# A change to a kernel

A Trainium2 kernel in raw Bass for eight cores. Each change is traced through the code before it is run; then its result is given, and at the end why.

## The inputs

From the reference program:

~~~python
D_MODEL = 2048
BATCH = 4
SEQ = 2048
DEPTH = 1
DEC_BATCH = 128
DEC_SEQ = 4
PAST_LEN = 16384
SSM_WIDTH = D_MODEL // 2
SSM_HEADDIM = 64
SSM_HEADS = SSM_WIDTH // SSM_HEADDIM
SSM_GROUPS = 2
SSM_REP = SSM_HEADS // SSM_GROUPS
D_STATE = 128
CONV_WIDTH = 4
CONV_DIM = SSM_WIDTH + 2 * SSM_GROUPS * D_STATE
SSD_CHUNK = 128
ATT_WIDTH = D_MODEL - SSM_WIDTH
HEAD_DIM = 64
ATT_HEADS = ATT_WIDTH // HEAD_DIM
KV_HEADS = 2
KV_REP = ATT_HEADS // KV_HEADS
WINDOW = 128
ROT_DIM = HEAD_DIM // 4
ROPE_THETA = 500000.0
MIX_WIDTH = SSM_WIDTH + ATT_WIDTH
IN_DIM = SSM_WIDTH + CONV_DIM + SSM_HEADS + ATT_WIDTH + 2 * KV_HEADS * HEAD_DIM
N_MEM = 256
X_HEADS = 4
X_HEAD_DIM = 128
X_WIDTH = X_HEADS * X_HEAD_DIM
D_FF = -(-8 * D_MODEL // (3 * 256)) * 256
EPS = 1e-5
def setup_inputs(seed: int = 0) -> dict:
    key = jax.random.key(seed)
    ks = jax.random.split(key, 30)
    L = DEPTH
    n_buf = min(WINDOW, PAST_LEN)
    def nrm(k, shape, scale):
        return jax.random.normal(k, shape, jnp.float32) * scale
    def gain(k, shape):
        return 1.0 + 0.05 * jax.random.normal(k, shape, jnp.float32)
    dt0 = jnp.exp(jax.random.uniform(ks[13], (L, SSM_HEADS), jnp.float32,
                                     minval=math.log(1e-3), maxval=math.log(1e-1)))
    dt_bias = dt0 + jnp.log(-jnp.expm1(-dt0))
    a_log = jnp.log(jax.random.uniform(ks[14], (L, SSM_HEADS), jnp.float32, minval=1.0, maxval=16.0))
    return {
        'x_prompt': nrm(ks[0], (BATCH, SEQ, D_MODEL), 1.0),
        'x_sample': nrm(ks[1], (DEC_BATCH, DEC_SEQ, D_MODEL), 1.0),
        'mem_prompt': nrm(ks[2], (BATCH, N_MEM, D_MODEL), 1.0),
        'state_ssm': nrm(ks[3], (L, DEC_BATCH, SSM_HEADS, SSM_HEADDIM, D_STATE), 0.5),
        'state_conv': nrm(ks[4], (L, DEC_BATCH, CONV_WIDTH - 1, CONV_DIM), 1.0),
        'cache_swa_k': nrm(ks[5], (L, DEC_BATCH, n_buf, KV_HEADS, HEAD_DIM), 1.0),
        'cache_swa_v': nrm(ks[6], (L, DEC_BATCH, n_buf, KV_HEADS, HEAD_DIM), 1.0),
        'cache_mem_k': nrm(ks[7], (L, DEC_BATCH, N_MEM, X_HEADS, X_HEAD_DIM), 1.0),
        'cache_mem_v': nrm(ks[8], (L, DEC_BATCH, N_MEM, X_HEADS, X_HEAD_DIM), 1.0),
        'norm_mix': gain(ks[9], (L, D_MODEL)),
        'w_in': nrm(ks[10], (L, D_MODEL, IN_DIM), D_MODEL ** -0.5),
        'conv_w': nrm(ks[11], (L, CONV_WIDTH, CONV_DIM), CONV_WIDTH ** -0.5),
        'conv_b': nrm(ks[12], (L, CONV_DIM), 0.02),
        'dt_bias': dt_bias,
        'a_log': a_log,
        'd_skip': gain(ks[15], (L, SSM_HEADS)),
        'gate_norm': gain(ks[16], (L, SSM_WIDTH)),
        'sinks': nrm(ks[17], (L, ATT_HEADS), 0.5),
        'w_out': nrm(ks[18], (L, MIX_WIDTH, D_MODEL), MIX_WIDTH ** -0.5),
        'norm_mem': gain(ks[19], (L, D_MODEL)),
        'norm_x': gain(ks[20], (L, D_MODEL)),
        'w_xq': nrm(ks[21], (L, D_MODEL, X_WIDTH), D_MODEL ** -0.5),
        'w_xk': nrm(ks[22], (L, D_MODEL, X_WIDTH), D_MODEL ** -0.5),
        'w_xv': nrm(ks[23], (L, D_MODEL, X_WIDTH), D_MODEL ** -0.5),
        'w_xo': nrm(ks[24], (L, X_WIDTH, D_MODEL), X_WIDTH ** -0.5),
        'norm_ffn': gain(ks[25], (L, D_MODEL)),
        'w_gate': nrm(ks[26], (L, D_MODEL, D_FF), D_MODEL ** -0.5),
        'w_up': nrm(ks[27], (L, D_MODEL, D_FF), D_MODEL ** -0.5),
        'w_down': nrm(ks[28], (L, D_FF, D_MODEL), D_FF ** -0.5),
        'norm_final': gain(ks[29], (D_MODEL,)),
    }
~~~

## The kernel

This version passes the check below. Parts that the changes do not touch are left out, as marked.

~~~python
import math
import numpy as np
import concourse.bass as bass
import concourse.mybir as mybir
F32 = mybir.dt.float32
BF16 = mybir.dt.bfloat16
AF = mybir.ActivationFunctionType
ALU = mybir.AluOpType
D = 2048
NK = 16
SEQ = 2048
HALF = 1024
# ... lines 13 to 18 left out
COL_Z, COL_XBC, COL_DT, COL_Q, COL_K, COL_V = 0, 1024, 2560, 2576, 3600, 3728
IN_DIM = 3856
C_ID, C_TRI, C_U, C_ONES, C_TRI4, C_U4, C_BLK4, C_OH, C_MC = 0, 128, 256, 384, 512, 576, 640, 704, 720
NCONST = 724
# ... lines 23 to 26 left out
class Marks:
# ... lines 28 to 34 left out
    def sem(self, name):
# ... lines 36 to 39 left out
    def sig(self, name, *idx, by=1):
        s = self.sem(name)
        self.count[name] += by
        self.marks[(name,) + idx] = self.count[name]
        self.latest[name.split('.')[0]] = (s, self.count[name])
        return s, by
    def at(self, name, *idx):
        s = self.sem(name)
        if self.table is None:
            return s, 1
        return s, self.table[(name,) + idx]
    def last(self, engine):
        return self.latest[engine]
    def total(self, name):
        return self.sem(name), self.count[name]
# ... lines 55 to 67 left out
class Place:
# ... lines 69 to 81 left out
    def ring(self, name, k, shape, dtype):
        return [self.put("%s_%d" % (name, i), shape, dtype) for i in range(k)]
# ... lines 84 to 87 left out
ALL = (0, 1, 2, 3, 4, 5, 6, 7)
LO = (0, 1, 2, 3)
HI = (4, 5, 6, 7)
GROUPS = ((0, 512), (512, 512), (HALF, TS))
def build(table):
# ... lines 93 to 95 left out
    at, sig, last = E.at, E.sig, E.last
    pe, act, dve, pool, sp = nc.tensor, nc.scalar, nc.vector, nc.gpsimd, nc.sync
    def din(name, shape):
        return nc.dram_tensor(name, list(shape), F32, kind="ExternalInput").ap()
    def dout(name, shape):
        return nc.dram_tensor(name, list(shape), F32, kind="ExternalOutput").ap()
    xo = din("xo", [HALF, D])
    xpv = din("xpv", [HALF, D])
    xs = din("xs", [TS, D])
    mem = din("mem", [256, D])
    sssm = din("sssm", [NSB, 128, 1024])
    sconv = din("sconv", [128, 12 * 48])
    ck = din("ck", [NSB, 128, 128])
    cv = din("cv", [NSB, 128, 128])
    ckt = din("ckt", [128, NSB, 128])
    cmk = din("cmk", [NSB, 128, 1024])
    cmv = din("cmv", [NSB, 256, 512])
    consts = din("consts", [128, NCONST])
    selbd = din("selbd", [128, 1024])
    pc = din("pc", [128, NPC])
    nrm = din("nrm", [128, 64])
    convw = din("convw", [128, 60])
    hv = din("hv", [4, 16])
# ... lines 119 to 125 stand in the diff
    w_xq = din("w_xq", [128, NK, 512])
    w_xk = din("w_xk", [128, NK, 512])
    w_xv = din("w_xv", [128, NK, 512])
    w_xo = din("w_xo", [128, 4, D])
    w_gate = din("w_gate", [22, 128, NK, 256])
    w_up = din("w_up", [22, 128, NK, 256])
    w_down = din("w_down", [128, 44 * D])
# ... lines 133 to 149 left out
    M = Place(nc, SBUF_LO, SBUF_HI)
    cst = M.put("cst", [128, NCONST], F32)
# ... lines 152 to 154 left out
    hvs = M.put("hvs", [128, 4, 16], F32)
# ... lines 156 to 168 left out
    gn = M.put("gn", [128, 1024], F32)
# ... lines 170 to 180 left out
    identf, tri, Um = cst[:, C_ID:C_ID + 128], cst[:, C_TRI:C_TRI + 128], cst[:, C_U:C_U + 128]
    onesf, one_col = cst[:, C_ONES:C_ONES + 128], cst[:, C_ONES:C_ONES + 1]
    tri4, U4, blk4 = cst[0:TS, C_TRI4:C_TRI4 + 64], cst[0:TS, C_U4:C_U4 + 64], cst[0:TS, C_BLK4:C_BLK4 + 64]
    onehot, maskc = cst[0:TS, C_OH:C_OH + 16], cst[:, C_MC:C_MC + 4]
    dtb, dskip, flag = hvs[:, 0, :], hvs[:, 2, :], pcs[:, 160:161]
    T_AT = SBUF_HI - NK * TALL * 2
    hT = Place(nc, T_AT, SBUF_HI).put("hT", [128, NK, TALL], BF16)
    mixT = Place(nc, T_AT, SBUF_HI).put("mixT", [128, NK, TALL], BF16)
    R0 = M.top
# ... lines 190 to 196 stand in the diff
    xin = A.ring("xin", 2, [128, D], F32)
    xn = A.ring("xn", 2, [128, D], BF16)
    XP_AT = A.top
    xs_p = A.put("xs_p", [128, 8, 1024], BF16)
    XP_END = A.top
    Bt_p = A.put("Bt_p", [128, 8, 256], BF16)
    xw_p = A.put("xw_p", [128, 1024], BF16)
    dt_p = A.put("dt_p", [128, 8, 16], F32)
    dtA_p = A.put("dtA_p", [128, 8, 16], F32)
    kvp = A.put("kvp", [128, 2, 128], F32)
    kbp = A.put("kbp", [128, 128], BF16)
    cbuf = A.ring("cbuf", 2, [128, 3 + 512], F32)
    cacc = A.ring("cacc", 2, [128, 512], F32)
    xcb = A.ring("xcb", 2, [128, 512], BF16)
    och = A.put("och", [128, 12, 3], F32)
    ta = A.put("ta", [128, 128], F32)
# ... lines 213 to 218 stand in the diff
    xs_t = X.put("xs_t", [128, 9, 1024], BF16)
    Bt = X.put("Bt", [128, 9, 256], BF16)
    BT = X.put("BT", [128, 2, TALL], BF16)
    CT = X.put("CT", [128, 2, TALL], BF16)
    Q = Place(nc, XI_AT, XP_AT)
    kvt = Q.ring("kvt", 2, [128, 2, 128], F32)
    kbb = Q.ring("kbb", 2, [128, 128], BF16)
    sct = Q.put("sct", [128, 12, 48], F32)
    sch = Q.put("sch", [128, 12, 48], F32)
    cbs = Q.ring("cbs", 4, [128, 16, 7], F32)
    accs = Q.ring("accs", 4, [128, 16, 4], F32)
    sxc = Q.ring("sxc", 4, [128, TS], BF16)
    wz = [Place(nc, W_AT + 16384 * (1 + i), DK_AT).put("wz_%d" % i, [128, NK, 512], BF16) for i in range(2)]
    wq = [Place(nc, a, a + 16384).put("wq_%d" % i, [128, NK, 512], BF16) for i, a in enumerate((XP_AT, W_AT))]
# ... lines 233 to 235 left out
    Pp = S1.ring("Pp", 2, [128, 4, 128], BF16)
    YA_AT = S1.top
    yA = S1.ring("yA", 2, [128, 1024], F32)
# ... lines 239 to 242 left out
    Po = S1.ring("Po", 2, [128, 4, 128], BF16)
    S2 = Place(nc, XP_END, T_AT)
    xdt = S2.ring("xdt", 2, [128, 1024], BF16)
    xw = S2.put("xw", [128, 1024], BF16)
    hbf = S2.put("hbf", [128, 1024], BF16)
    ov = S2.ring("ov", 2, [128, 4, 65], F32)
    zs = S2.put("zs", [128, 1024], BF16)
    qbf = S2.ring("qbf", 2, [128, 512], BF16)
    qT = S2.ring("qT", 2, [128, 8, 128], BF16)
# ... lines 252 to 287 left out
    xin4 = C1.ring("xin4", 4, [128, 512], F32)
    C2 = Place(nc, W_AT + 32768, R_AT)
    xn1 = C2.ring("xn1", 2, [128, D], BF16)
    SG_AT = C2.top
    sg = C2.ring("sg", 2, [128, 512], F32)
    SG_END = C2.top
    PTs = C2.ring("PTs", 2, [128, 4, 2, 4], BF16)
    h2T, h3T = mixT, mixT
    mkvf = Place(nc, SG_AT, SG_END).ring("mkvf", 2, [128, 512], F32)
    memT = Place(nc, OX_AT, XR_AT).put("memT", [128, NK, 256], BF16)
    xin1 = Place(nc, XR_AT, W_AT).put("xin1", [128, D], F32)
    C3 = Place(nc, XR_AT, W_AT)
    PT = C3.ring("PT", 2, [128, 2, 512], BF16)
    rden = C3.ring("rden", 2, [128, 512], F32)
# ... lines 302 to 308 left out
    wgu = [F.put("w%s_%d" % (nm, i), [128, NK, 256], BF16) for i in range(2) for nm in ("g", "u")]
# ... lines 310 to 312 left out
    wd = G.ring("wd", 2, [128, 10, 256], BF16)
# ... lines 314 to 316 left out
    WB = {
        'dk': (wdk, w_dk), 'x0': (wxb[0], w_xbc[0]), 'x1': (wxb[1], w_xbc[1]), 'x2': (wxb[2], w_xbc[2]),
        'z0': (wz[0], w_z[0]), 'z1': (wz[1], w_z[1]), 'q0': (wq[0], w_q[0]), 'q1': (wq[1], w_q[1]),
        'wo0': (wblk[0], w_out[0]), 'wo1': (wblk[1], w_out[1]), 'wo2': (wblk[2], w_out[2]), 'wo3': (wblk[0], w_out[3]),
        'xk': (wblk[2], w_xk), 'xv': (wblk[0], w_xv), 'xq': (wblk[1], w_xq),
# ... lines 322 to 327 stand in the diff
        return WSEM[name], name
    ORDER = [(g, cc) for cs in (range(4), range(4, 8), range(8, 10)) for g in (0, 1) for cc in cs]
    NP = len(ORDER)
# ... lines 331 to 336 stand in the diff
        if i == 7:
            return kvo[:, 0, :], kvo[:, 1, :]
        if i == 8:
# ... lines 340 to 344 left out
        g, cc = ORDER[n]
# ... lines 346 to 356 left out
    NORM = {
# ... lines 358 to 365 left out
    def xn_of(tag, t):
        return xn[t % 2] if tag == 'in' else xn1[XN.index((tag, t)) % 2]
# ... lines 368 to 370 left out
    FR = (0, 1, 2, 3, 4, 5)
    R6 = (2, 3, 4, 5, 6, 7)
    RD, RS, RV, RL = (0, 1), (2, 3), (4, 5), (6, 7)
    def pe_bank(ring, key, freed):
        b, old = B.take(ring, key, freed)
        if old is not None:
            pe.wait_ge(*at(*old))
        return b
    def pe_acc(out, lhs, rhs, n=NK):
# ... lines 380 to 382 left out
    def ks(ap):
        return [ap[:, k] for k in range(ap.shape[1])]
    def pe_norm(tag, t, ring=ALL):
        rows = NORM[tag][t][0]
        src = xn_of(tag, t)
        pe.wait_ge(*at('act.xn', tag, t))
        for half in range(2):
            b = pe_bank(ring, ('ntr', tag, t, half), ('dve.nT', tag, t, half))
            pt = bankb(b).rearrange("p (k t) -> p k t", k=8)
            for k in range(8):
                kk = half * 8 + k
                i = pe.transpose(pt[:, k, 0:rows], src[0:rows, kk * 128:(kk + 1) * 128], identb[0:rows, 0:rows])
            i.then_inc(*sig('pe.ntr', tag, t, half))
    def pe_dt(tag, src, tiles):
        b = pe_bank(FR, ('dt', tag), ('dve.dt', 'dta', tag))
        for j, i in enumerate(tiles):
            rows = trows(i)
            m = pe_acc(bank(b)[0:rows, j * 16:j * 16 + 16], ks(src[:, :, i * 128:i * 128 + rows]), ks(wdk[:, :, 0:16]))
        m.then_inc(*sig('pe.dt', tag))
    def pe_kv(i):
        src = hTp[:, :, 896:1024] if i == 9 else own(i)
        rows = 128 if i == 9 else trows(i)
        b = pe_bank(FR, ('kv', i), ('act.kv', 'vf', i))
        pe_acc(bank(b)[0:rows, 0:256], ks(src), ks(wdk[:, :, 16:272])).then_inc(*sig('pe.kvp', 'kv', i))
    def pe_ktr(i):
        rows = 128 if i == 9 else trows(i)
# ... lines 409 to 426 stand in the diff
        g, cc = ORDER[n]
        if cc >= 10:
            return
        pe.wait_ge(*at('act.xc', n))
        b = pe_bank(FR, ('xtr', n), ('dve.xst', n))
        src = xc_of(n)
        for t in range(4):
            i = pe.transpose(bankb(b)[:, t * 128:(t + 1) * 128], src[:, t * 128:(t + 1) * 128], identb)
        i.then_inc(*sig('pe.xtr', n))
    def pe_xtrs(cc):
        pe.wait_ge(*at('act.sxc', cc))
        b = pe_bank(FR, ('xtrs', cc), ('dve.xss', cc))
        pe.transpose(bankb(b)[0:TS, 0:128], sxc_of(cc), identb).then_inc(*sig('pe.xtrs', cc))
    def pe_steps(tag, dtA, n, rows, tri_m, ones_m, ring):
        pe.wait_ge(*at('dve.dt', 'dtA', tag))
        b = pe_bank(ring, ('cs', tag), ('act.tot', tag))
# ... lines 443 to 451 left out
            m = pe.matmul(bank(6 + g), lhsT=Bt_p[:, c, g * 128:(g + 1) * 128], rhs=xw_p[:, g * 512:(g + 1) * 512],
                          start=(c == 0), stop=(c == 7))
        m.then_inc(*sig('pe.su', 'p', c))
# ... lines 455 to 480 stand in the diff
                pe_ktr(9)
            if m == 2:
                pe_steps('p', dtA_p.rearrange("p a b -> p (a b)"), 8, 128, tri, onesf, FR)
            if 5 <= m < 13:
                pe_psum_state(m - 5)
            if m > 0 and m % 8 == 7:
                for c4 in range(4):
                    pe_xs(cc - 3 + c4)
# ... lines 489 to 497 left out
            if m == 13:
                pe_steps('o', dtA_o[:, 0:8, :].rearrange("p a b -> p (a b)"), 8, 128, tri, onesf, FR)
            if m == 14:
                pe_steps('s', dtA_o[0:TS, 8, :], 1, TS, tri4, blk4, FR)
        pe_xtrs(8)
        pe_xtrs(9)
    def pe_q(i, h, part):
        rows = trows(i)
# ... lines 506 to 510 left out
        for k in range(8 * part, 8 * part + 8):
            m = pe.matmul(o, lhsT=own(i)[:, k], rhs=wq[h][:, k], start=(k == 0), stop=(k == NK - 1))
# ... lines 513 to 515 left out
        rows = trows(i)
# ... lines 517 to 526 left out
        rows = trows(i)
# ... lines 528 to 708 left out
    def pe_outproj():
        pe.wait_ge(*at('act.mx', 8))
        pe.wait_ge(*at('act.swa', 'am', 8))
        for blk in range(4):
            wb = wslot('wo%d' % blk)
            pe.wait_ge(*at(*wsem('wo%d' % blk)))
            for j, i in enumerate(T3 if blk == 3 else range(9)):
                rows = trows(i)
                b = pe_bank(ALL, ('wo', blk, i), ('dve.x1', blk, i))
                pe_acc(bank(b)[0:rows], ks(mixT[:, :, i * 128:i * 128 + rows]), ks(wb)).then_inc(*sig('pe.wo', blk, i))
# ... lines 719 to 722 left out
    def pe_memkv():
        pe.wait_ge(*at('dve.nT', 'mem', 1, 1))
        pe.wait_ge(*at(*wsem('xk')))
        for h in range(4):
            b = pe_bank(ALL, ('mkT', h), ('act.mem', 'mkT', h))
            pe_acc(bank(b)[:, 0:256], ks(wslot('xk')[:, :, h * 128:(h + 1) * 128]), ks(memT)).then_inc(*sig('pe.mem', 'mkT', h))
        for (nm, isv) in (('xk', 0), ('xv', 1)):
            pe.wait_ge(*at(*wsem(nm)))
            for mt in range(2):
                b = pe_bank(ALL, ('mkv', isv, mt), ('act.mem', 'mkv', isv, mt))
                pe_acc(bank(b), ks(memT[:, :, mt * 128:(mt + 1) * 128]), ks(wslot(nm))).then_inc(*sig('pe.mem', 'mkv', isv, mt))
    def pe_xq():
        wb = wslot('xq')
        pe.wait_ge(*at(*wsem('xq')))
        for gi in (2, 0, 1):
            g0, gsz = GROUPS[gi]
            pe.wait_ge(*at('dve.nT', 'x', (3, 7, 8)[gi], 1))
            for h in range(4):
                b = pe_bank(ALL, ('xq', h, gi), ('act.xq', h, gi))
                pe_acc(bank(b)[:, 0:gsz], ks(wb[:, :, h * 128:(h + 1) * 128]),
                       ks(h2T[:, :, g0:g0 + gsz])).then_inc(*sig('pe.xq', h, gi))
# ... lines 744 to 801 left out
        rows = trows(i)
# ... lines 803 to 821 left out
    def pe_ffn():
        n = 0
        m = 0
        for fb, nf in enumerate(FB):
            for blk in range(nf // 2):
                pe.wait_ge(*at('wg%d' % (n % 2), n))
                pe.wait_ge(*at('wu%d' % (n % 2), n))
                for c2 in range(2):
                    for gi, (g0, gsz) in enumerate(GROUPS):
                        if n == 0 and c2 == 0:
                            if gi == 2:
                                pe_norm('ffn', 8)
                            pe.wait_ge(*at('dve.nT', 'ffn', (3, 7, 8)[gi], 1))
                        b = pe_bank(ALL, ('fg', n, c2, gi), ('act.sg', n, c2, gi))
                        pe_acc(bank(b)[:, 0:gsz], ks(wg[n % 2][:, :, c2 * 128:(c2 + 1) * 128]),
                               ks(h3T[:, :, g0:g0 + gsz])).then_inc(*sig('pe.ffn', 'fg', n, c2, gi))
                        b = pe_bank(ALL, ('fu', n, c2, gi), ('dve.aT', n, c2, gi))
                        pe_acc(bank(b)[:, 0:gsz], ks(wu[n % 2][:, :, c2 * 128:(c2 + 1) * 128]),
                               ks(h3T[:, :, g0:g0 + gsz])).then_inc(*sig('pe.ffn', 'fu', n, c2, gi))
# ... lines 841 to 858 left out
        for q in range(2):
            b = pe_bank(ALL, ('fl', 8, q), ('dve.x4', 8, q))
            for c in range(4):
                mm = pe_acc(bank(b)[:, c * TS:(c + 1) * TS], ks(wdl[:, 2 + 2 * q + c // 2, :, c % 2 * 128:c % 2 * 128 + 128]),
                            ks(aT[:, 0:8, HALF:TALL]), 8)
# ... lines 864 to 889 left out
        pe_ffn()
    def act_norm_a(tag, t):
        rows, src = NORM[tag][t][0:2]
# ... lines 893 to 901 stand in the diff
                       bias=eps_t[0:rows]).then_inc(*sig('act.std', tag, t))
# ... lines 903 to 908 stand in the diff
        t1, t2 = ta[0:rows, 0:n * 16], tb[0:rows, 0:n * 16]
        act.wait_ge(*at('dve.dt', 'dta', tag))
        act.activation(out=t2, in_=t1, func=AF.Abs).then_inc(*sig('act.step'))
# ... lines 912 to 915 left out
    def act_xb(n):
        cc = ORDER[n][1]
        b = bank(B.of[('xb', n)])
        act.wait_ge(*at('pe.xb', n))
# ... lines 920 to 925 left out
        act.activation(out=cacc[n % 2], in_=b, func=AF.Identity, scale=cw[:, cc, 3:4],
                       bias=cw[:, cc, 4:5]).then_inc(*sig('act.tap', n))
    def act_xc(n):
        g, cc = ORDER[n]
# ... lines 930 to 963 left out
        rows = 128 if i == 9 else trows(i)
# ... lines 965 to 969 left out
        act.activation(out=kf[0:rows], in_=b[0:rows, 0:128], func=AF.Copy).then_inc(*sig('act.kv', 'kf', i))
        act.activation(out=vf[0:rows], in_=b[0:rows, 128:256], func=AF.Copy).then_inc(*sig('act.kv', 'vf', i))
    def act_front():
# ... lines 973 to 983 stand in the diff
        act.wait_ge(*at('cst2', 'all'))
        for n in range(NX):
            g, cc = ORDER[n]
# ... lines 987 to 994 left out
            if m >= 8 and m % 8 == 0:
                for c4 in range(4):
                    act_cbs(cc - 4 + c4)
            if m == 10:
                act_dt('o', 128, 8)
            if 11 <= m < 20:
                act_kv(m - 11)
# ... lines 1002 to 1010 stand in the diff
                act_steps_b('p', 8, 128, 0)
            if m >= 8 and m % 8 == 1:
                for c4 in range(4):
                    act_sxc((m // 8 - 1) * 4 + c4)
# ... lines 1015 to 1021 left out
            if n == 4:
                act.activation(out=a_neg, in_=hvs[:, 1, :], func=AF.Exp).then_inc(*sig('act.step', 'aexp'))
                act.activation(out=esink, in_=hvs[:, 3, :], func=AF.Exp).then_inc(*sig('act.step', 'esink'))
            if n - 1 in NA:
                act_norm_b('in', NA[n - 1])
            if n in NA:
                act_norm_a('in', NA[n])
        for c4 in range(8, 12):
            act_cbs(c4)
        act_xc(NX - 1)
        for c4 in range(8, 12):
            act_sxc(c4)
    def act_z(c, h):
        rows = trows(c)
# ... lines 1036 to 1040 left out
    def act_qc(i, h):
        rows = trows(i)
# ... lines 1043 to 1045 left out
        else:
            act.wait_ge(*at('pool.halo', NX - 1))
# ... lines 1048 to 1060 left out
        for nm, dst in (('sp', Pp), ('so', Po)):
# ... lines 1062 to 1140 left out
    def act_sample_swa():
# ... lines 1142 to 1150 left out
        for nm, dst in (('oc', oc_sb), ('dc', dc_sb), ('on', on_sb), ('dn', dn_sb)):
            for g in range(2):
                act.wait_ge(*at('pe.sw', nm, g))
                act.activation(out=dst[:, g * 512:(g + 1) * 512], in_=bank(B.of[(nm, g)])[0:64], func=AF.Copy).then_inc(*sig('act.sw', nm, g))
# ... lines 1155 to 1158 left out
    def act_norm(tag, t):
        n = XN.index((tag, t))
        if tag == 'x':
            act.wait_ge(*at('dve.x1', 3, t))
        elif tag == 'mem':
            act.wait_ge(*at('mem', t))
        else:
            act.wait_ge(*at('dve.x2', t, 3))
        if n >= 2:
            act.wait_ge(*at('pe.ntr', *XN[n - 2], 1))
# ... lines 1169 to 1260 left out
    def dve_rstd(tag, t):
        rows = NORM[tag][t][0] if tag != 'fin' else trows(TF[t])
        s4 = t % 4
        dve.wait_ge(*at('act.std', tag, t))
        dve.reciprocal(out=nst[0:rows, 8 + s4:9 + s4], in_=nst[0:rows, 4 + s4:5 + s4]).then_inc(*sig('dve.rstd', tag, t))
    def dve_nT(tag, t):
        rows, _, wi, dst, c0 = NORM[tag][t]
        for half in range(2):
            dve.wait_ge(*at('pe.ntr', tag, t, half))
            tt(dst[:, half * 8:half * 8 + 8, c0:c0 + rows],
               bankb(B.of[('ntr', tag, t, half)]).rearrange("p (k t) -> p k t", k=8)[:, :, 0:rows],
               bc(nrms[:, wi, half * 8:half * 8 + 8].unsqueeze(2), [128, 8, rows]), ALU.mult, 'dve.nT', tag, t, half)
# ... lines 1273 to 1289 left out
    def dve_kv(i):
        rows = 128 if i == 9 else trows(i)
        kf, vf = kv_dst(i)
        k3 = heads(kf[0:rows], 2)
        x1, x2 = k3[:, :, 0:8], k3[:, :, 8:16]
# ... lines 1295 to 1308 left out
        dve.tensor_copy(out=kbb_of(i)[0:rows], in_=kf[0:rows]).then_inc(*sig('dve.kv', 'kb', i))
# ... lines 1310 to 1312 left out
        rows = 128 if i == 9 else trows(i)
        dve.wait_ge(*at('pe.kvp', 'ktr', i))
        dve.tensor_copy(out=kT[:, kcol(i):kcol(i) + rows], in_=bankb(B.of[('ktr', i)])[:, 0:rows]).then_inc(*sig('dve.kv', 'kT', i))
    def dve_conv(n):
        cc = ORDER[n][1]
        cb, acc = cbuf[n % 2], cacc[n % 2]
        dve.wait_ge(*at('pool.h1', n))
        dve.wait_ge(*at('act.tap', n))
# ... lines 1321 to 1325 left out
    def dve_convs(c0):
        for k in range(4):
            for cc in range(c0, c0 + 4):
                src, acc = cbs[cc % 4], accs[cc % 4]
# ... lines 1330 to 1341 left out
        g, cc = ORDER[n]
# ... lines 1343 to 1369 left out
    def dve_xw(tag, c):
        rows = trows(c)
        src, dst = (xs_p, xw_p) if tag == 'p' else (xs_t, xw)
# ... lines 1373 to 1375 left out
        tt(heads(dst[0:rows], 16), heads(src[0:rows, c, :], 16), bc(wend[0:rows, c, :].unsqueeze(2), [rows, 16, 64]), ALU.mult,
           'dve.xw', tag, c)
    def dve_front():
# ... lines 1379 to 1389 stand in the diff
            if n >= 3:
                dve_xst(n - 3)
            if m == 0:
# ... lines 1393 to 1418 left out
                dve_steps_a('o', 8, 128, 0)
            if m == 16:
                dve_steps_b('o', 8, 128, 0, dt_o[:, 0:8, :])
# ... lines 1422 to 1436 stand in the diff
                dve_xw('p', m - 4)
            if n == 5:
                dve.wait_ge(*at('act.step', 'aexp'))
                dve.tensor_scalar(out=a_neg, in0=a_neg, scalar1=-1.0, scalar2=None, op0=ALU.mult).then_inc(*sig('dve.step'))
                dve.tensor_copy(out=onesb, in_=onesf).then_inc(*sig('dve.step'))
            if n == 6:
                for dst, src in ((bown, tri), (bprev, Um)):
                    dve.tensor_scalar(out=dst, in0=src, scalar1=32768.0, scalar2=-32768.0, op0=ALU.mult,
# ... lines 1445 to 1453 left out
        dve_xst(NX - 3)
# ... lines 1455 to 1457 left out
    def dve_rope_q(i, h):
        rows = trows(i)
        b = bank(B.of[('q', h, i)])[0:rows].rearrange("p (n d) -> p n d", n=8)
        x1, x2 = b[:, :, 0:8], b[:, :, 8:16]
# ... lines 1462 to 1467 left out
        tt(v[0], x1, c, ALU.mult)
        tt(v[1], x2, s, ALU.mult)
# ... lines 1470 to 1475 left out
        rows = trows(i)
# ... lines 1477 to 1507 left out
    def dve_yz(c, rows):
        ya = yA[c % 2][0:rows]
        dve.wait_ge(*at('pool.ssd', 'yA', c))
# ... lines 1511 to 1516 stand in the diff
        for g in range(2):
            sl = slice(g * 512, (g + 1) * 512)
            dve.scalar_tensor_tensor(out=ymix[0:rows, sl], in0=yA[c % 2][0:rows, sl], scalar=g4[0:rows, 4 + g:5 + g],
                                     in1=gn[0:rows, sl], op0=ALU.mult, op1=ALU.mult).then_inc(*sig('dve.ymix', c, g))
# ... lines 1521 to 1617 left out
    def dve_outproj():
        for s in range(NSB - NH, NSB):
            dve.wait_ge(*at('hs%d' % (s % NH), s))
        dve.wait_ge(*at('kvout', 'all'))
# ... lines 1622 to 1659 left out
        rows = trows(i)
# ... lines 1661 to 1708 left out
    def dve_final():
# ... lines 1710 to 1718 left out
        for p in range(10):
# ... lines 1720 to 1730 left out
            if p >= 1:
# ... lines 1732 to 1734 left out
                dve_rstd('fin', p - 1)
# ... lines 1736 to 1747 left out
        dve_final()
    def load_w(name):
        dst = wslot(name)
# ... lines 1751 to 1756 stand in the diff
        pool.tensor_tensor(out=out, in0=in0, in1=in1, op=op).then_inc(*sig(*mark))
    def pool_h1(n):
        g, cc = ORDER[n]
# ... lines 1760 to 1772 left out
        g, cc = ORDER[n]
# ... lines 1774 to 1791 left out
        rows = trows(c)
# ... lines 1793 to 1797 left out
        rows = trows(c)
# ... lines 1799 to 1805 left out
        rows = trows(c)
# ... lines 1807 to 1810 left out
    def pool_ya(c):
        rows = trows(c)
        ya = yA[c % 2][0:rows]
        pool.wait_ge(*at('pool.ssd', 'yB', c))
        pool.wait_ge(*at('dve.yd', c, 1))
# ... lines 1816 to 1823 stand in the diff
            cc = ORDER[n][1]
            pool_h1(n)
            if m > 0 and m % 8 == 7:
                for c4 in range(4):
                    pool_cbs(cc - 3 + c4)
            pool_h2(n)
            if m > 0 and m % 8 == 7:
                for c4 in range(4):
                    pool_sch(cc - 3 + c4)
            if n == 4:
                load_w('dk')
                load_w('x2')
            if m == 8:
                pool.wait_ge(*at('pe.xs', 3))
                load_w('q1')
            if m == 13:
                pool.wait_ge(*at('pe.su', 'p', 7))
                load_w('q0')
            if m == 16:
                pool.wait_ge(*at('pe.xs', 7))
                load_w('z0')
        pool.wait_ge(*at('pe.xs', 11))
        load_w('z1')
# ... lines 1847 to 1866 left out
    def load_cm(s):
        pool.dma_start(out=mkb[s % 4], in_=cmk[s].rearrange("d (h m) -> d h m", h=4)).then_inc(*sig('mk%d' % (s % 4), s, by=16))
        pool.dma_start(out=mvb[s % 4], in_=cmv[s].rearrange("(mt m) c -> m mt c", m=128)).then_inc(*sig('mv%d' % (s % 4), s, by=16))
    def load_gu(n):
        for k0 in range(0, NK, 4):
            pool.dma_start(out=wg[n % 2][:, k0:k0 + 4], in_=w_gate[n, :, k0:k0 + 4]).then_inc(*sig('wg%d' % (n % 2), n, by=16))
        for k0 in range(0, NK, 4):
            pool.dma_start(out=wu[n % 2][:, k0:k0 + 4], in_=w_up[n, :, k0:k0 + 4]).then_inc(*sig('wu%d' % (n % 2), n, by=16))
    def pool_program():
# ... lines 1876 to 1879 left out
        pool.dma_start(out=kcT, in_=ckt).then_inc(*sig('kct', by=16))
        pool.dma_start(out=vc_b, in_=cv.rearrange("b j c -> j b c")).then_inc(*sig('vcb', by=16))
# ... lines 1882 to 1900 left out
        for cb in range(4):
            pool.dma_start(out=wbo[:, :, cb * 512:(cb + 1) * 512], in_=w_xo[:, :, cb * 512:(cb + 1) * 512]).then_inc(*sig('wxo', by=16))
# ... lines 1903 to 1917 left out
        for nf in FB:
# ... lines 1919 to 1924 left out
            for cb in range(8 if f0 < 36 else 2):
# ... lines 1926 to 1928 left out
                for fq in range(0, nf, 5):
                    fe = min(nf, fq + 5)
                    pool.dma_start(out=wd[m % 2][:, fq:fe, :], in_=w_down[:, d0 + fq * 256:d0 + fe * 256].rearrange("p (f n) -> p f n", n=256)).then_inc(*sig('wd%d' % (m % 2), m, by=16))
# ... lines 1932 to 1934 left out
        for cb in range(2, 8):
            d0 = 36 * D + cb * 8 * 256
            pool.dma_start(out=wdl[:, cb - 2], in_=w_down[:, d0:d0 + 2048].rearrange("p (f n) -> p f n", n=256)).then_inc(*sig('wl%d' % min(cb - 2, 2), cb, by=16))
    def sp_program():
        def load_x(t):
            rows = NORM['in'][t][0]
            src = xpv[t * 128:(t + 1) * 128, :] if t < 8 else (xo[(t - 8) * 128:(t - 7) * 128, :] if t < 16 else xs)
            if t >= 6:
                sp.wait_ge(*at('act.xn', 'in', t - 6 if t < 8 else t - 2))
            sp.dma_start(out=xin[xslot(t)][0:rows], in_=src).then_inc(*sig('x%d' % xslot(t), t, by=16))
        sp.dma_start(out=cst, in_=consts).then_inc(*sig('cst', by=16))
# ... lines 1946 to 1951 stand in the diff
        sp.wait_ge(*at('pool.sch', 11))
        sp.dma_start(out=s_conv.rearrange("p (a b) -> p a b", a=12), in_=sch).then_inc(*sig('scv', by=16))
        sp.wait_ge(*at('pool.halo', NX - 1))
        sp.dma_start(out=o_conv.rearrange("p (a b) -> p a b", a=12), in_=och).then_inc(*sig('ocv', by=16))
        sp.wait_ge(*at('dve.kv', 'krope', 8))
        sp.wait_ge(*at('act.kv', 'vf', 8))
        sp.dma_start(out=o_k, in_=kvo[:, 0, :]).then_inc(*sig('kvout', by=16))
        sp.dma_start(out=o_v, in_=kvo[:, 1, :]).then_inc(*sig('kvout', by=16))
        for l in range(4):
            sp.dma_start(out=s_k[:, 124 + l, :], in_=kvo[l:TS:4, 2, :]).then_inc(*sig('kvout', by=16))
            sp.dma_start(out=s_v[:, 124 + l, :], in_=kvo[l:TS:4, 3, :]).then_inc(*sig('kvout', *(('all',) if l == 3 else ()), by=16))
        sp.dma_start(out=s_k[:, 0:124, :], in_=ck[:, 4:128, :]).then_inc(*sig('kvold', by=16))
        sp.dma_start(out=s_v[:, 0:124, :], in_=cv[:, 4:128, :]).then_inc(*sig('kvold', by=16))
        sp.wait_ge(*at('pe.q', 0, 8))
        sp.dma_start(out=selb, in_=selbd.rearrange("p (b t) -> p b t", b=16)).then_inc(*sig('selb', by=16))
        sp.wait_ge(*at('pe.z', 1, 8))
        for s in range(NH):
            sp.dma_start(out=h0f[s], in_=sssm[s]).then_inc(*sig('h0f%d' % s, s, by=16))
        sp.wait_ge(*at('dve.st', 'o', 7, 1))
        sp.dma_start(out=o_ssm, in_=state).then_inc(*sig('ossm', by=16))
        for s in range(NSB):
            sp.wait_ge(*at('dve.sm', 'hn', s, 1))
            sp.dma_start(out=s_ssm[s], in_=h0f[s % NH]).then_inc(*sig('hs%d' % (s % NH), s, by=16))
            if 1 <= s <= NSB - NH:
                sp.wait_ge(*at('hs%d' % ((s - 1) % NH), s - 1))
                sp.dma_start(out=h0f[(s - 1) % NH], in_=sssm[s - 1 + NH]).then_inc(*sig('h0f%d' % ((s - 1) % NH), s - 1 + NH, by=16))
# ... lines 1978 to 1980 left out
        for n, (blk, i) in enumerate(tiles):
            rows = trows(i)
            if n >= 4:
                sp.wait_ge(*at('dve.x1', *tiles[n - 4]))
            src = xo[i * 128:(i + 1) * 128, blk * 512:(blk + 1) * 512] if i < 8 else xs[:, blk * 512:(blk + 1) * 512]
            sp.dma_start(out=xin4[n % 4][0:rows], in_=src).then_inc(*sig('x%d' % (2 + n % 4), 'r', n, by=16))
        for t in T3[5:]:
            sp.wait_ge(*at('dve.x1', 3, t))
        for mt in range(2):
            if mt == 1:
                sp.wait_ge(*at('act.xn', 'mem', 0))
            sp.dma_start(out=xin1, in_=mem[mt * 128:(mt + 1) * 128, :]).then_inc(*sig('mem', mt, by=16))
        for isv in range(2):
            for mt in range(2):
                sp.wait_ge(*at('act.mem', 'mkv', isv, mt))
                sp.dma_start(out=(o_mv if isv else o_mk)[mt * 128:(mt + 1) * 128, :], in_=mkvf[mt]).then_inc(*sig('mko%d' % mt, 2 * isv + mt, by=16))
        sp.wait_ge(*at('pe.ffn', 'fu', 21, 1, 2))
        sp.dma_start(out=nfb, in_=nfin.partition_broadcast(128)).then_inc(*sig('nfb', by=16))
        for p, t in enumerate(TF):
            rows = trows(t)
            sp.wait_ge(*at('dve.yt', p))
            sp.dma_start(out=y[t * 128:(t + 1) * 128, :] if t < 8 else ys, in_=resid[0:rows, t, :]).then_inc(*sig('yo', t, by=16))
# ... lines 2003 to 2032 left out
def make_selb():
    selb = (np.arange(64)[None, :] // 4 == np.arange(16)[:, None])
    return np.ascontiguousarray(np.broadcast_to(selb.reshape(1, 1024), (128, 1024)).astype(np.float32))
# ... lines 2036 to 2049 left out
def block_weights(inp):
    def kb(w, n):
        k, m = w.shape
        return np.ascontiguousarray(w.reshape(k // 128, 128, m // n, n).transpose(2, 1, 0, 3))
    def g(name):
        return np.asarray(inp[name][0], dtype=np.float32)
    w = g('w_in')
    cols = [COL_Q + a + o + i for a in (0, 256) for o in (0, 512) for i in range(256)]
    dk = np.concatenate([w[:, COL_DT:COL_DT + 16], w[:, COL_K:COL_K + 256]], 1)
    wd = g('w_down').reshape(44, 128, 8, 256)
    parts, f0 = [], 0
# ... lines 2061 to 2067 stand in the diff
def make_in_maps(inp, cores=range(8)):
    f = lambda a: np.ascontiguousarray(np.asarray(a, dtype=np.float32))
    consts = make_consts()
    nrm = np.stack([f(inp['norm_mix'][0]), f(inp['norm_x'][0]), f(inp['norm_ffn'][0]), f(inp['norm_mem'][0])], 0)
    nrm = np.ascontiguousarray(nrm.reshape(4, 16, 128).transpose(2, 0, 1).reshape(128, 64))
    cwv = np.concatenate([f(inp['conv_w'][0]), f(inp['conv_b'][0])[None]], 0)
    cwv = np.ascontiguousarray(cwv.reshape(5, 12, 128).transpose(2, 1, 0).reshape(128, 60))
    hv = np.stack([f(inp['dt_bias'][0]), f(inp['a_log'][0]), f(inp['d_skip'][0]), f(inp['sinks'][0])], 0)
    shared = dict(consts=consts, selbd=make_selb(), nrm=nrm, convw=cwv, hv=f(hv), gnorm=f(inp['gate_norm'][0]), nfin=f(inp['norm_final']),
                  **block_weights(inp))
    xp = inp['x_prompt']; maps = []
    for c in cores:
        b, h = c // 2, c % 2
        m = dict(shared)
# ... lines 2082 to 2084 left out
        m['xs'] = f(np.asarray(inp['x_sample'])[sb].reshape(TS, D))
        m['mem'] = f(inp['mem_prompt'][b])
        m['sssm'] = f(np.asarray(inp['state_ssm'])[0, sb].reshape(NSB, 1024, 128).transpose(0, 2, 1))
        m['sconv'] = f(np.asarray(inp['state_conv'])[0, sb].reshape(48, 12, 128).transpose(2, 1, 0).reshape(128, 576))
        m['ck'] = f(np.asarray(inp['cache_swa_k'])[0, sb].reshape(NSB, 128, 128))
        m['ckt'] = f(m['ck'].transpose(2, 0, 1))
        m['cv'] = f(np.asarray(inp['cache_swa_v'])[0, sb].reshape(NSB, 128, 128))
        m['cmk'] = f(np.asarray(inp['cache_mem_k'])[0, sb].reshape(NSB, 256, 4, 128).transpose(0, 3, 2, 1).reshape(NSB, 128, 1024))
        m['cmv'] = f(np.asarray(inp['cache_mem_v'])[0, sb].reshape(NSB, 256, 512))
# ... lines 2094 to 2127 left out
~~~

## The check

Each version is built for the chip and then run in the instruction-level simulator with its race detector on. The run must end, and the outputs must be finite and agree with the reference within bounds. A version can fail by a data race, a semaphore race, a deadlock, NaN or inf, wrong values, a read of memory that it has not written, or a refusal by the build. The simulator fills memory that was never written with NaN and refuses most reads of bytes that still belong to an earlier tile.

## Change 1, to the kernel above

~~~diff
--- before.py
+++ after.py
@@ -119,7 +119,7 @@
     gnorm = din("gnorm", [1024])
     nfin = din("nfin", [D])
     w_dk = din("w_dk", [128, NK, 272])
-    w_xbc = din("w_xbc", [3, 128, NK, 512])
+    w_xbc = din("w_xbc", [3, 128, 4, NK, 128])
     w_z = din("w_z", [2, 128, NK, 512])
     w_q = din("w_q", [2, 128, NK, 512])
     w_out = din("w_out", [4, 128, NK, 512])
@@ -190,7 +190,7 @@
     A = Place(nc, R0, T_AT)
     hTp = A.put("hTp", [128, NK, HALF], BF16)
     W_AT = A.top
-    wxb = A.ring("wxb", 3, [128, NK, 512], BF16)
+    wxb = A.ring("wxb", 3, [128, 4, NK, 128], BF16)
     DK_AT = A.top
     wdk = A.put("wdk", [128, NK, 272], BF16)
     XI_AT = A.top
@@ -213,6 +213,7 @@
     tb = A.put("tb", [128, 128], F32)
     kvs = A.put("kvs", [128, 64], F32)
     xin += Place(nc, T_AT, SBUF_HI).ring("xine", 4, [128, D], F32)
+    sqx = xs_p[:, 4:6, :].rearrange("p t c -> p (t c)")
     def xslot(t):
         return t if t < 6 else t % 2
     X = Place(nc, R0, W_AT)
@@ -322,6 +323,7 @@
     }
     WSEM = {'dk': 'wa', 'x0': 'wb', 'x1': 'wc', 'x2': 'wd', 'q0': 'wa', 'q1': 'wb', 'z0': 'wc', 'z1': 'wd',
             'wo0': 'we', 'wo1': 'wf', 'wo2': 'wg', 'wo3': 'we', 'xk': 'wg', 'xv': 'we', 'xq': 'wf'}
+    XSEM = ('wg0', 'wg1', 'wu0', 'wu1')
     def wslot(name):
         return WB[name][0]
     def wsem(name):
@@ -331,6 +333,7 @@
     ORDER += [(g, cc) for b in range(3) for g in (2, 3) for cc in range(4 * b, 4 * b + 4)]
     NX = len(ORDER)
     NA = {3: 8, 5: 9, 7: 10, 10: 11, 12: 12, 14: 13, 16: 14, 19: 15, 22: 16}
+    XT = {4: (), 5: (0,), 6: (1, 2), 7: (3, 4), 8: (5, 6)}
     def kv_dst(i):
         if i == 9:
             return kvp[:, 0, :], kvp[:, 1, :]
@@ -409,18 +412,18 @@
         pe.wait_ge(*at('dve.kv', 'kb', i))
         b = pe_bank(FR, ('ktr', i), ('dve.kv', 'kT', i))
         pe.transpose(bankb(b)[:, 0:rows], kbb_of(i)[0:rows], identb[0:rows, 0:rows]).then_inc(*sig('pe.kvp', 'ktr', i))
-    def pe_xb(n):
+    def pe_xb(n, ring=FR):
         g, cc = ORDER[n]
-        wcol = ks(wxb[cc // 4][:, :, (cc % 4) * 128:(cc % 4 + 1) * 128])
+        wcol = ks(wxb[cc // 4][:, cc % 4])
         src = hTp[:, :, g * 512:(g + 1) * 512] if g < 2 else hT[:, :, (g - 2) * 512:(g - 1) * 512]
-        b = pe_bank(FR, ('xb', n), ('act.tap', n))
+        b = pe_bank(ring, ('xb', n), ('act.tap', n))
         pe_acc(bank(b), wcol, ks(src)).then_inc(*sig('pe.xb', n))
     def pe_ch(cc):
-        wcol = ks(wxb[2][:, :, (cc % 4) * 128:(cc % 4 + 1) * 128])
+        wcol = ks(wxb[2][:, cc % 4])
         b = pe_bank(FR, ('ch', cc), ('act.ch', cc))
         pe_acc(bank(b)[:, 0:16], wcol, ks(hTp[:, :, HALF - 16:HALF])).then_inc(*sig('pe.ch', cc))
     def pe_xs(cc):
-        wcol = ks(wxb[cc // 4][:, :, (cc % 4) * 128:(cc % 4 + 1) * 128])
+        wcol = ks(wxb[cc // 4][:, cc % 4])
         b = pe_bank(FR, ('xs', cc), ('act.cbs', cc))
         pe_acc(bank(b)[:, 0:TS], wcol, ks(hT[:, :, HALF:TALL])).then_inc(*sig('pe.xs', cc))
     def pe_xtr(n):
@@ -455,26 +458,30 @@
     def pe_front():
         pe.wait_ge(*at('dve.one', 'const'))
         for t in range(4):
-            pe_norm('in', t, FR)
-        for n in range(NX):
+            pe_norm('in', t, LO)
+        for n in range(4):
+            pe.wait_ge(*at(XSEM[n], 'x0', n))
+            if n == 0:
+                pe.wait_ge(*at('dve.nT', 'in', 3, 1))
+            pe_xb(n, (4 + n,))
+            if n >= 1:
+                pe_norm('in', 3 + n, LO)
+        pe_norm('in', 7, LO)
+        for n in range(4, NX):
             g, cc = ORDER[n]
             m = n - NP
-            if n == 4:
-                pe_norm('in', 7, FR)
             if m == 0:
                 pe_ch(10)
                 pe_ch(11)
                 pe.wait_ge(*at(*wsem('dk')))
                 pe_dt('p', hTp, range(8))
                 pe_kv(9)
-            if n in (0, 8, 16):
+            if n in (8, 16):
                 pe.wait_ge(*at(*wsem('x%d' % (n // 8))))
             pe.wait_ge(*at('dve.nT', 'in', 4 * g + 3, 1))
             pe_xb(n)
-            if n >= 2:
-                pe_xtr(n - 2)
-            if 1 <= n < 4:
-                pe_norm('in', 3 + n, FR)
+            for k in XT.get(n, (n - 2,)):
+                pe_xtr(k)
             if n - 2 in NA:
                 pe_norm('in', NA[n - 2], FR)
             if m == 1:
@@ -893,9 +900,9 @@
         s4 = t % 4
         if tag == 'in':
             act.wait_ge(*at('x%d' % xslot(t), t))
-            if t >= 2:
+            if t >= 8:
                 act.wait_ge(*at('pe.ntr', tag, t - 2, 1))
-        act.activation(out=xn_of(tag, t)[0:rows], in_=src[0:rows], func=AF.Square,
+        act.activation(out=sqx if tag == 'in' and t < 8 else xn_of(tag, t)[0:rows], in_=src[0:rows], func=AF.Square,
                        accum_out=nst[0:rows, s4:s4 + 1]).then_inc(*sig('act.step'))
         act.wait_ge(*last('act'))
         act.activation(out=nst[0:rows, 4 + s4:5 + s4], in_=nst[0:rows, s4:s4 + 1], func=AF.Sqrt, scale=1.0 / D,
@@ -903,6 +910,8 @@
     def act_norm_b(tag, t):
         rows, src = NORM[tag][t][0:2]
         act.wait_ge(*at('dve.rstd', tag, t))
+        if tag == 'in' and 2 <= t < 8:
+            act.wait_ge(*at('pe.ntr', tag, t - 2, 1))
         act.activation(out=xn_of(tag, t)[0:rows], in_=src[0:rows], func=AF.Copy,
                        scale=nst[0:rows, 8 + t % 4:9 + t % 4]).then_inc(*sig('act.xn', tag, t))
     def act_dt(tag, rows, n):
@@ -973,11 +982,10 @@
         act.dma_start(out=pcs, in_=pc).then_inc(*sig('cst2', by=16))
         act.dma_start(out=cw, in_=convw.rearrange("p (a b) -> p a b", a=12)).then_inc(*sig('cst2', by=16))
         for i in range(4):
-            act.dma_start(out=hvs[:, i, :], in_=hv[i].partition_broadcast(128)).then_inc(*sig('cst2', by=16))
-        act.dma_start(out=gn, in_=gnorm.partition_broadcast(128)).then_inc(*sig('cst2', 'all', by=16))
+            act.dma_start(out=hvs[:, i, :], in_=hv[i].partition_broadcast(128)).then_inc(*sig('cst2', *(('all',) if i == 3 else ()), by=16))
         act.wait_ge(*at('dve.one', 'const'))
-        for t in range(5):
-            if t < 4:
+        for t in range(9):
+            if t < 8:
                 act_norm_a('in', t)
             if t >= 1:
                 act_norm_b('in', t - 1)
@@ -1002,9 +1010,6 @@
             if m == 14:
                 act_steps_a('o', 8, 128, 0)
             act_xb(n)
-            if n < 4:
-                act_norm_a('in', 4 + n)
-                act_norm_b('in', 4 + n)
             if n >= 1:
                 act_xc(n - 1)
             if m == 4:
@@ -1379,11 +1384,11 @@
         dve.wait_ge(*at('cst', 'all'))
         dve.tensor_copy(out=identb, in_=identf).then_inc(*sig('dve.step'))
         dve.memset(eps_t, EPS).then_inc(*sig('dve.one', 'const'))
-        for t in range(4):
+        for t in range(8):
             dve_rstd('in', t)
             if t >= 1:
                 dve_nT('in', t - 1)
-        dve_nT('in', 3)
+        dve_nT('in', 7)
         dve.wait_ge(*at('cst2', 'all'))
         for n in range(NX):
             m = n - NP
@@ -1422,15 +1427,9 @@
                 dve_steps_a('s', 1, TS, 8)
             if m == 17:
                 dve_steps_b('s', 1, TS, 8, dt_o[0:TS, 8:9, :])
-            if 2 <= n < 5:
-                dve_nT('in', 2 + n)
-            if n == 4:
-                dve_nT('in', 7)
             if n - 3 in NA:
                 dve_nT('in', NA[n - 3])
             dve_conv(n)
-            if n < 4:
-                dve_rstd('in', 4 + n)
             if n in NA:
                 dve_rstd('in', NA[n])
             if 5 <= m < 12:
@@ -1511,6 +1510,8 @@
         dve.wait_ge(*at('act.z', 1, c))
         tt(ya, ya, zs[0:rows], ALU.mult, 'dve.yz', c)
     def dve_ymix(c, rows):
+        if c == 0:
+            dve.wait_ge(*at('cst', 'gn'))
         dve.wait_ge(*at('act.gstd', c))
         dve.reciprocal(out=g4[0:rows, 4:6], in_=g4[0:rows, 2:4]).then_inc(*sig('dve.step'))
         vchain()
@@ -1751,6 +1752,10 @@
         sem = wsem(name)
         src = WB[name][1]
         n = src.shape[2]
+        if name in ('x1', 'x2'):
+            for c4 in range(4):
+                pool.dma_start(out=dst[:, c4], in_=src[:, c4]).then_inc(*sig(*sem, by=16))
+            return
         for k0 in range(0, NK, 4):
             pool.dma_start(out=dst[:, k0:k0 + 4, 0:n], in_=src[:, k0:k0 + 4]).then_inc(*sig(*sem, by=16))
     def ptt(out, in0, in1, op, *mark):
@@ -1816,8 +1821,12 @@
         ptt(ya, ya, yB[0:rows], ALU.add, 'pool.ssd', 'yA', c)
     def pool_front():
         pool.memset(v_tok[:, :, :, 64:65], 1.0).then_inc(*sig('pool.vones'))
-        load_w('x0')
-        pool.wait_ge(*at('act.xn', 'in', 3))
+        for c4 in range(4):
+            if c4 >= 1:
+                t = (1, 3, 4)[c4 - 1]
+                pool.wait_ge(*at('x%d' % t, t))
+            pool.dma_start(out=wxb[0][:, c4], in_=w_xbc[0, :, c4]).then_inc(*sig(XSEM[c4], 'x0', c4, by=16))
+        pool.wait_ge(*at('act.xn', 'in', 6))
         load_w('x1')
         for n in range(NX):
             m = n - NP
@@ -1946,6 +1955,8 @@
         sp.dma_start(out=nrms, in_=nrm.rearrange("p (a b) -> p a b", a=4)).then_inc(*sig('cst', 'all', by=16))
         for t in range(17):
             load_x(t)
+            if t == 10:
+                sp.dma_start(out=gn, in_=gnorm.partition_broadcast(128)).then_inc(*sig('cst', 'gn', by=16))
         sp.wait_ge(*at('act.xn', 'in', 16))
         sp.wait_ge(*at('pe.ntr', 'in', 16, 1))
         sp.dma_start(out=sct, in_=sconv.rearrange("p (a b) -> p a b", a=12)).then_inc(*sig('sct', by=16))
@@ -2061,7 +2072,7 @@
     for nf in (10, 10, 8, 8, 8):
         parts.append(wd[f0:f0 + nf].transpose(1, 2, 0, 3).reshape(128, -1))
         f0 += nf
-    return dict(w_dk=kb(dk, 272)[0], w_xbc=kb(w[:, COL_XBC:COL_XBC + 1536], 512), w_z=kb(w[:, COL_Z:COL_Z + 1024], 512),
+    return dict(w_dk=kb(dk, 272)[0], w_xbc=np.ascontiguousarray(kb(w[:, COL_XBC:COL_XBC + 1536], 128).reshape(3, 4, 128, NK, 128).transpose(0, 2, 1, 3, 4)), w_z=kb(w[:, COL_Z:COL_Z + 1024], 512),
                 w_q=kb(w[:, cols], 512), w_out=kb(g('w_out'), 512), w_xq=kb(g('w_xq'), 512)[0], w_xk=kb(g('w_xk'), 512)[0],
                 w_xv=kb(g('w_xv'), 512)[0], w_xo=kb(g('w_xo'), D)[0], w_gate=kb(g('w_gate'), 256), w_up=kb(g('w_up'), 256),
                 w_down=np.ascontiguousarray(np.concatenate(parts, 1)))
~~~

### Trace

1. The diff, in order.
 - `w_xbc` becomes [3,128,4,NK,128]; `wxb` becomes a ring of 3 tiles [128,4,NK,128] BF16, 16384 bytes per partition as before.
 - `sqx` is a view of `xs_p[:, 4:6, :]`, 2048 BF16 columns.
 - `XSEM` reuses the names wg0, wg1, wu0, wu1 for x0's four pieces; `XT` reschedules the prefix transposes.
 - `pe_xb` gains a ring; `pe_xb`, `pe_ch`, `pe_xs` index `wxb[..][:, cc % 4]`.
 - `pe_front`: norms 0-7 on LO banks 0-3, xb 0-3 on banks 4-7, then the loop from n=4.
 - ACT: Square of tiles 0-7 goes to `sqx`; the `pe.ntr` wait moves to `act_norm_b`; all eight norms run before the loop; `gn` leaves the ACT queue.
 - DVE: rstd and nT for 0-7 move ahead of the loop; `dve_ymix` waits on ('cst','gn').
 - Pool: new loads of x0, x1, x2. SP: `gn` after t=10. Host: new layout of `w_xbc`.

2. Host layout. `kb(w,128)` gives [12,128,16,128] = (column block, partition, k, column). Reshape to (3,4,128,16,128) and transpose (0,2,1,3,4) gives (3,128,4,16,128). Piece c4 of block b is column block 4b+c4, equal to cc. `ks` of a [128,16,128] view yields 16 slices of [128,128]. For cc=10, `wxb[2][:, 2]` is right. This closes.

3. `load_w('x1')` evaluates `n = src.shape[2]`, now 4, then takes the new branch and returns. Each piece adds 16, and the four idx-less `sig(*sem, by=16)` calls leave the mark at the fourth total, as `wsem` names one mark. x0 no longer uses 'wb', whose other printed users are x1? `WSEM` gives x0 'wb', x1 'wc', x2 'wd', q1 'wb', z0 'wc', z1 'wd'. On 'wb' q1 is now first and its mark becomes 64 by the same counter. Does anything wait on `wsem('x0')`? The PE loop drops n=0 from `(8, 16)`, so no printed line does. This closes.

4. XSEM: x0 pieces bring each of wg0, wg1, wu0, wu1 to 16. The later `load_gu(0)` adds four increments to wg0, mark 80. Could a wait at 16 be met by other increments? Only piece 0 increments wg0 before the FFN loads. The FFN's first loads must follow consumption of x0; wg shares memory rebuilt long after, on Pool, so the wait at 16 has been passed on PE. Is the FFN load ordered after the PE's wait? Its slot overlaps earlier tiles whose PE reads need waits; the lines of `pool_program` are left out, but Pool's order after its `pe.xs` waits already places Pool behind PE's pieces in program order. `pool.wait_ge(*at('pe.xs', 3))` follows the four XSEM waits on PE. The semaphore case closes.

5. Pool's x0 pieces wait on `x1`, `x3`, `x4` loads: `('x%d' % t, t)`, slots 1, 3, 4 for t under 6. Each mark is 16. Slot 1 is next loaded by t=7 (7%2=1), semaphore x1 to 32; that load waits `act.xn in 1`. Is a wait on x1>=16 still well defined if it is passed late? The wait is a ge and the increments 16 then 32 are separated: t=7 is issued only after `act.xn` for 1, which follows the ACT wait x1>=16, so the first 16 are already there. Reaching 16 cannot mix increments. Slots 3 and 4 lie in `xine`, and their semaphores are reused by 'r' loads only much later. Closed.

6. SP order against the deadlock question. SP t=6 waits `act.xn in 0`, t=7 `act.xn in 1`, t=8 waits index t-2=6, t=9 waits 7, t=10 waits 8. ACT norm 8 sits at n=3 inside the main loop: norm_a 8 at n=3, norm_b 8 at n=4. SP for t=11 waits 9. The `gn` DMA after t=10 needs `act.xn in 8` only. Closed. The SP load t=8 uses slot 0 (8%2), last held by tile 6, released by `act.xn in 6`: right.

7. `hT` and `xine` overlap at T_AT: slots 2-5 hold tiles 2-5, `hT` is first written by `dve_nT('in',8)` at n=6 on DVE. ACT's last read of tile 5 precedes `act.xn in 5`, then ntr 5, then nT 5, earlier on DVE. Closed.

8. Norm pipeline, ACT/DVE/PE. ACT order: a0; a1,b0; a2,b1; a3,b2; ...; a7,b6; b7. b2 waits ntr 0, b3 ntr 1. DVE: rstd0, rstd1, nT0, rstd2, nT1, ... rstd7, nT6, nT7. PE: norms 0-3, then xb0 after nT 3, xb1, norm 4, xb2, norm 5, xb3, norm 6, norm 7. b6 waits ntr 4. b4 waits ntr 2, available. nT3 needs rstd4 first on DVE: rstd4 needs act.std 4, ACT a4 comes before b3; fine. rstd5 precedes nT4; act a5 comes before b4. PE norm 4 needs xn 4, b4 follows a5, which needs x5 load. No loop. `nst` column s4: a4 overwrites columns 0, 4 while b0 read column 8; a4 after b3, rstd0 done before b0. rstd4 writes column 8 after act.std 4, which follows b0 on ACT. Closed.

9. Banks. Norms t, half on LO: eight takes in norms 0-3, wrapping with waits on `dve.nT`. Norm 2 needs nT 0; nT 0 follows rstd1, which has no dependence on PE. xb0-3 on banks 4-7 fresh; later FR takes must wait `act.tap` 0 or 1, or nT. ACT enters its loop only after b7, which needs ntr 5 and x7; PE norm 7 needs xn 7, no xb evacuation. xb 4 then waits nT 7 of g=1; bank FR might need nT 6/7 or act.tap 0, all reachable. `pe_psum_state` uses banks 6, 7: xb2, xb3 there are read by `act.tap` 2, 3. Is the matmul to bank 6 at m=5 (n=25) ordered after? PE waited `act.xc` 2 and 3 in `pe_xtr` at n=6 and 7; `act.xc` n follows tap n on ACT and the conv. Closed.

10. XT: 4:(), 5:(0), 6:(1,2), 7:(3,4), 8:(5,6), 9:(7). All once, in order. xtr 4 at n=7, after xb7. DVE `dve_xst(n-3)` at n=3 needs xtr 0, which PE issues at n=5, after xb 5. Does xb 5 depend on DVE past its n=3? It needs nT 7 only when g=1: ORDER[4..7] is g=1; nT 7 comes before the DVE loop. Its bank in FR: xb 4 and 5 may take banks last held by nT or by xb 0/1 (`act.tap`). ACT n=0 tap needs pe.xb 0. ACT tap 2 writes `cacc[0]`, needing ACT xc 0 after DVE conv 0: all before DVE n=3. Fine.

11. xtr 2 at n=6 needs `act.xc 2`, needing DVE conv 2, before DVE n=3. DVE n=4 `dve_xst(1)` needs xtr 1, at PE n=6 after xb 6; conv 3 lies after `dve_xst(0)` at n=3. xtr 3, 4 at n=7: xc 4 needs conv 4, after dve_xst(1) (n=6, before xtr 2). Good. dve_xst(2) at DVE n=5 needs xtr 2: PE n=6, needs xc 2. n=8: xtr 5, 6; conv 6 after `dve_xst(3)`; xtr 3 at n=7. xc 6 needs xb 6, issued. Banks of xb 7, 8: FR has six, the latest outstanding xb at n=7 are 4-7 plus xtr 1, 2. Take order: xb4, xb5, xtr0, xb6, xtr1, xtr2, xb7, xtr3, xtr4, xb8. xb7 reuses xb4's bank, needs tap 4; ACT tap 4 needs cacc[0] after xc 2, conv 2: reached. xtr3 reuses xb5: tap 5 follows xc 3 on ACT, needing conv 3, after dve_xst(0): xtr 0 issued. xtr4 reuses xtr0: dve_xst(0). xb8 reuses xb6: tap 6 follows xc 4, conv 4 after dve_xst(1). xtr5 reuses xtr1. xtr6 reuses xtr2: dve_xst(2) at n=5. xb9 reuses xb7: tap 7 after xc 5, conv 5 after dve_xst(2). No cycle.

12. `xcb` is a ring of 2: xc n overwrites the buffer of n-2, so `act_xc(2)` must wait `pe.xtr 0`, and xc 4 waits xtr 2. At PE n=6: xtr 1, 2; xtr 2 needs xc 2, needs xtr 0 at n=5. At n=7: xtr 4 needs xc 4, needs xtr 2. At n=8: xc 6 needs xtr 4. But bank waits: xb7 needs tap 4, after xc 3 on ACT (tap 4 precedes xc 3), with xc 2 needing xtr 0. xtr3's bank: tap 5 after xc 3, needing xtr 1, issued. xb8: tap 6 after xc 4, needing xtr 2, issued. xb9: tap 7 after xc 5, xtr 3, issued. Closes.

13. `sqx` aliases `xs_p` tiles 4-5, written by DVE `dve_xst` for g=1, from n=4 on. The ACT Squares end before act.std 7, which DVE's rstd 7 awaited. Successive Squares on ACT write the same bytes; each is followed by `act.wait_ge(*last('act'))` before the Sqrt, so it has completed. Is `xs_p` overlapped by `wq[0]` at XP_AT? q0 loads at m=13, long after. Nothing reads `sqx`. Closed.

14. `gn` is now on 'cst'. The earlier waits ('cst','all') have a mark over the consts and nrm increments; `gn` adds 16 after. Is the gn issue ordered after those waits? It follows `act.xn in 8`, behind `dve.one`, itself behind DVE's cst wait. ACT and PE wait on `dve.one`. The mark total is complete then. `dve_ymix` waits at c==0; is c=0 the first call? Its callers are left out; rows c order 0..8 is suggested, not shown, by `yA[c % 2]`. The semaphore's 'cst2' 'all' mark now sits on hv i=3, the last. Closed.

15. `act_norm_b` waits moved: with t<8 the xn slot is written only by b, whose wait is on ntr t-2; for t=0,1 fresh. t=8 a waits ntr 6: PE norm 6 precedes its loop. xn 7 at slot 1 for t=9 waits ntr 7. Closed. The Pool's `act.xn in 6` before x1: ACT b6 needs ntr 4, PE xb0, xb1 need x0 pieces 0 and 1, already issued ahead; pieces 2, 3 wait on x3, x4 only. Closed.

16. Every dependence followed closes. The riskiest access is the delayed transpose schedule with the two-deep `xcb`; `XT`'s 5:(0,), 6:(1,2) closes it. The forecast is a pass, with residual doubt over left-out lines.

Verdict before the run: it passes the check (chance of passing: 77 in 100).

### Result

The version deadlocked.

~~~text
DeadlockException: Deadlock detected!
simulate(): machine quiescent with 5 timeline(s) still parked — deadlock:
  Core 0: PE waits for ACT, ACT waits for PE.
  Core 0: PE is stuck at I-472 (EventSemaphore, just before kernel.py:397): act.xn (Sem101) is 8 and must be >= 9. ACT I-14864 (Activation, kernel.py:915) would add 1, but comes 5 instructions after I-14859, where ACT is stuck; 28 more instructions would add to it.
  Core 0: ACT is stuck at I-14859 (EventSemaphore, just before kernel.py:942): pe.xtr (Sem110) is 1 and must be >= 2. PE I-514 (Matmult, kernel.py:437) would add 1, but comes 42 instructions after I-472, where PE is stuck; 38 more instructions would add to it.
  Core 0: DVE is stuck at I-16837 (EventSemaphore, just before kernel.py:1354): pe.xtr (Sem110) is 1 and must be >= 2. PE I-514 (Matmult, kernel.py:437) would add 1, but comes 42 instructions after I-472, where PE is stuck; 38 more instructions would add to it.
  Core 0: PL is stuck at I-20048 (EventSemaphore, just before kernel.py:1781): act.cb (Sem215) is 5 and must be >= 6. ACT I-14868 (Activation, kernel.py:932) would add 1, but comes 9 instructions after I-14859, where ACT is stuck; 38 more instructions would add to it.
  Core 0: SP is stuck at I-20923 (EventSemaphore, just before kernel.py:1953): act.xn (Sem101) is 8 and must be >= 9. ACT I-14864 (Activation, kernel.py:915) would add 1, but comes 5 instructions after I-14859, where ACT is stuck; 28 more instructions would add to it.
~~~

## Trying a fix

PE is stuck on `act.xn` 9, the wait of `pe_norm('in', 8)`, reached at PE n=5 because `NA[3]` is 8. ACT adds that count in `act_norm_b('in', 8)` at its n=4, but `act_xc(3)` comes first there. It reuses the `xcb` buffer of chunk 1 and waits for `pe.xtr` 2. `pe.xtr` is 1: `XT` places transpose 0 at n=5 and transpose 1 only at n=6, behind the norm. DVE, in `dve_xst(1)`, waits for the same transpose; SP needs `act.xn` 9; Pool needs ACT's sixth `act.cb`. The `XT` line set it off; the earlier order had issued `pe_xtr(1)` at n=3. A repair can issue transpose 1 before norm 8, and moving it to n=5 keeps the change's delayed schedule. Norms 9 and 10 need transposes 3 and 5 first, and have them.

~~~diff
--- before.py
+++ after.py
@@ -334,5 +334,5 @@
     NX = len(ORDER)
     NA = {3: 8, 5: 9, 7: 10, 10: 11, 12: 12, 14: 13, 16: 14, 19: 15, 22: 16}
-    XT = {4: (), 5: (0,), 6: (1, 2), 7: (3, 4), 8: (5, 6)}
+    XT = {4: (), 5: (0, 1), 6: (2,), 7: (3, 4), 8: (5, 6)}
     def kv_dst(i):
         if i == 9:
~~~

`pe_xtr(1)` needs `act.xc` 1, which ACT reaches at n=2 without any transpose. Then `act_xc(3)` proceeds, norm 8 is scaled and PE leaves n=5. Each transpose is still issued once and in order. The bank takes shift: transpose 4 may wait for `dve.nT` of norm 8, which follows `dve_xst(3)`, already served. The remaining risks are a left-out detail of `B.take` and a race that the deadlock hid; both seem small. Chance of passing: 86 in 100.

The patched version passed the check.

The run confirms that issuing transpose 1 at n=5 removes the deadlock and that the race detector finds nothing behind it; the patched version was not run on a chip. It cures the fault: `XT` only reorders, and no wait is added or dropped. It gives up one trip of the delay planned for transpose 1. The shift of banks that the forecast expected rests on the left-out `B.take`, and the run shows no order of banks.

## Why change 1 failed

A wait that blocks an engine also holds every instruction behind it on that engine; this comes from the code and the message. Before the change, transpose n-2 was issued in trip n, ahead of the norm that `NA` places in that trip, which kept these lines safe. The line at which ACT waits is left out; that it guards the `xcb` buffer in `act_xc(3)` is read from the ring of two, the printed order of ACT's calls and the count in the message. On a chip the waits would be just as circular, and the Trainium skill's page on debugging hangs names unsatisfiable semaphore waits as a cause of hangs.

The trace in hindsight. Steps 11 and 12 failed. The "Take order: xb4, xb5, xtr0, xb6" leaves out `pe_norm('in', NA[n - 2], FR)`, which stands right after the `XT` loop and puts norm 8 between transpose 0 and xb 6, with two bank takes of its own. Step 12 used the right rule for `xcb`, but its "tap 5 after xc 3, needing xtr 1, issued" took transpose 1 as issued, because the order it worked from had no norm in front.

Step 6 had "norm_b 8 at n=4", yet closed without asking what ACT must pass first in that trip: the printed order is `act_xb(n)`, `act_xc(n - 1)`, `act_norm_b`. So step 12's "Closes" and step 16's pass rested on an incomplete PE queue.

Step 8 also says "a4 after b3"; the loop runs `act_norm_a` for t=4 before `act_norm_b` for t=3. That is harmless here, since a4 writes columns 0 and 4 and b3 reads column 11. Step 3 is wrong that `src.shape[2]` is now 4: `w_xbc[1]` is [128, 4, NK, 128], so it is 16, and the new branch returns before `n` is used. Its `sig` calls are not without an index either, since `wsem` returns the semaphore's name and the load's name; the mark is still the fourth total. Step 12 also writes that tap 4 comes "after xc 3 on ACT"; its own bracket has the right order.

The patched version keeps every entry of `NA` and changes only where transpose 1 stands in that queue.

To carry over. When a change delays one kind of instruction in an engine's schedule, write out that engine's full order, including unchanged calls between, and check for each blocking wait what the other engine must pass first.
